# A change to a kernel

A Trainium2 kernel in raw Bass. Each change is traced through the code before it is run; then its result is given, and at the end why.

## The inputs

From the reference program:

~~~python
D_MODEL = 1024
BATCH = 1
SEQ = 512
DEPTH = 1
CHUNK = 64
M_HEADS = 4
M_HEAD_DIM = D_MODEL // M_HEADS
M_WIDTH = M_HEADS * M_HEAD_DIM
CONV_K = 4
SGU_BLOCK = 128
SGU_GROUPS = 4
SGU_WIDTH = D_MODEL
SGU_GROUP_DIM = SGU_WIDTH // SGU_GROUPS
D_FF = 2816
PROJ_SIZES = (M_WIDTH, M_WIDTH, M_WIDTH, M_WIDTH, M_HEADS, M_HEADS, 2 * SGU_WIDTH, D_MODEL, D_MODEL)
N_PROJ = 4 * M_WIDTH + 2 * M_HEADS + 2 * SGU_WIDTH + 2 * D_MODEL
RMS_EPS = 1e-6
LN_EPS = 1e-5
HEAD_DIM = 64
N_SB_HEADS = 8
N_DIFF_HEADS = 4
N_DIFF_MAPS = 2 * N_DIFF_HEADS
SB_WIDTH = N_SB_HEADS * HEAD_DIM
DIFF_V_DIM = 2 * HEAD_DIM
DIFF_WIDTH = N_DIFF_HEADS * DIFF_V_DIM
DIFF_QK_WIDTH = N_DIFF_MAPS * HEAD_DIM
MIX_WIDTH = SB_WIDTH + DIFF_WIDTH
IN_PROJ_WIDTH = 3 * SB_WIDTH + 2 * DIFF_QK_WIDTH + DIFF_WIDTH
CONV_WIDTH = 3
PLE_DIM = 256
N_BUCKETS = 32
MAX_DISTANCE = 128
Q_BLOCK = 128
EPS = 1e-6
_drawn_inputs = setup_inputs
def setup_inputs(seed=0):
    out = dict(first_inputs(seed))
    for name, value in second_inputs(seed + 1).items():
        if name != "x":
            out[name + "_2"] = value
    return out
def setup_inputs(seed=0):
    import zlib
    import numpy as np
    out = dict(_drawn_inputs(seed))
    spreads = {}
    factors = {'mlstm_conv_b': 8.0,
     'mlstm_b_igate': 64.0,
     'mlstm_head_norm_g': 3.185,
     'sgu_norm_g': 3.767,
     'sgu_norm_b': 23.429,
     'ffn2_norm_g': 2.813,
     'lambda_q1_2': 6.979,
     'lambda_k1_2': 5.922,
     'lambda_q2_2': 180.032,
     'conv_b_2': 4.588,
     'g_ple_2': 7.865,
     'lambda_k2_2': 64.0}
    for name, (base, spread) in spreads.items():
        noise = np.random.default_rng([zlib.crc32(name.encode()), seed]).standard_normal(out[name].shape)
        drawn = base * np.exp(spread * noise) if base else spread * noise
        out[name] = __import__('jax').numpy.asarray(drawn.astype(out[name].dtype))
    for name, factor in factors.items():
        out[name] = (out[name] * factor).astype(out[name].dtype)
    return out
~~~

## The kernel

This version passes the check below. Parts that the changes do not touch are left out, as marked.

~~~python
from contextlib import ExitStack
import numpy as np
import concourse.bass as bass
from concourse import mybir
F32 = mybir.dt.float32
F32R = mybir.dt.float32r
ALU = mybir.AluOpType
ACT = mybir.ActivationFunctionType
AXX = mybir.AxisListType.X
OFF = [0, 512, 1024, 896]
ROFF = [896, 1024, 512, 0]
NEG = -1.0e30
NLE = "natural_log_exp_and_others"
NU = 312
MIX_ORDER = [("qk", 1), ("og", 0), ("og", 1), ("qk", 2), ("og", 2), ("og", 3), ("qk", 3),
             ("og", 4), ("og", 5), ("og", 6), ("og", 7)]
AO_ORDER = [0, 4, 1, 5, 2, 6, 7, 3]
ATT_ORDER = [("qk", 0), ("v", (0, 0)), ("qk", 1), ("v", (1, 0)), ("qk", 2), ("qk", 3), ("v", (0, 1)), ("qk", 4),
             ("v", (1, 1)), ("qk", 5), ("qk", 7), ("qk", 6)]
COLS = dict(g1=0, gmix=8, g2=16, gfin=24, ghead=32, gattn=40, gffn=48, gple=56, gfin2=64,
            cw=72, cb=136, cw2=152, cb2=284, gsub=328)
NCOL = 329
GATE_AT = {
# ... lines 24 to 28 left out
MIX_AT = {
# ... lines 30 to 43 left out
ATT_AT = {
# ... lines 45 to 67 left out
AO_AT = {
# ... lines 69 to 99 left out
def make_plan():
    plan = []
    def step(*s):
        plan.append(s)
    def shorts(text):
        for s in short_steps(text):
            plan.append(s)
    def split(u):
        if u < NU:
            step("split", u)
    def pair(st, p, u, at=None, evac=(), freed=None):
        for half in range(2):
            split(u + half + 2)
            for kk in range(4):
# ... lines 114 to 121 left out
                shorts((at or {}).get((u + half, kk), ""))
    def tgroup(st, c, u, extra=None):
        for uu in range(4):
            split(u + uu + 2)
            for kk in range(2):
                for i in range(4):
                    step("tg", st, c, u + uu, uu, kk, i)
                    for s in (extra or {}).get((uu, kk, i), ()):
                        step(*s)
    def ffn(f, gen, gnext, u, held, at, hook=None):
        waiting = []
        late = f == "c"
# ... lines 134 to 212 left out
    for kind, n in MIX_ORDER:
# ... lines 214 to 243 left out
    for kind, n in ATT_ORDER:
# ... lines 245 to 323 left out
    def __init__(self, sem, plan, **emits):
        self.sem, self.count = sem, {}
        for kind, *args in plan:
            if kind in emits:
                for key in emits[kind](*args):
                    key = key if isinstance(key, tuple) else (key,)
                    assert key not in self.count, key
                    self.count[key] = len(self.count) + 1
    def at(self, *key):
        return self.sem, self.count[key]
def build(nc, D, out):
    ctx = ExitStack()
    with ctx:
        _build(nc, D, out, ctx)
def _build(nc, D, out, ctx):
    plan = make_plan()
    def sem(name):
        return ctx.enter_context(nc.semaphore(name))
    def sb(name, shape, dt=F32, stack=None):
        return (stack or ctx).enter_context(nc.sbuf_tensor(name, shape, dt))
    cols = sb("cols", [128, NCOL])
    rc = sb("rc", [128, 8])
    gfa = sb("gfa", [128, 8])
    lamt = sb("lamt", [128, 8])
    eps6 = sb("eps6", [128, 1])
    eps5 = sb("eps5", [128, 1])
    rcs = sb("rcs", [128, 4, 4])
    sb("pad", [128, 88])
    x = sb("x", [128, 8, 512])
    xh = sb("xh", [128, 8, 512], F32R)
    xl = sb("xl", [128, 8, 512], F32R)
    wraw = sb("wraw", [128, 3, 1024])
    wh = sb("wh", [128, 3, 1024], F32R)
    wl = sb("wl", [128, 3, 1024], F32R)
    R = sb("R", [128, 512])
    R1 = sb("R1", [128, 512])
    ssq = sb("ssq", [128, 512])
    ssg = sb("ssg", [128, 512])
    ones = sb("ones", [128, 128])
    onesr = sb("onesr", [128, 128], F32R)
    ident = sb("ident", [128, 128])
    psum = ctx.enter_context(nc.psum_tensor("psum", [128, 4096], F32))
    def ffn_mem(tag, stack):
        sb(f"fpad{tag}", [128, 128], F32, stack)
        return (sb(f"hh{tag}", [128, 22, 512], F32R, stack), sb(f"hl{tag}", [128, 22, 512], F32R, stack),
                sb(f"ft{tag}", [128, 7, 512], F32, stack))
    tabs = ExitStack()
    hha, hla, tmpa = ffn_mem("a", tabs)
    oh = sb("oh", [32, 640], F32, tabs)
    rbt = sb("rbt", [32, 8], F32, tabs)
    e8 = sb("e8", [8, 640], F32, tabs)
    lr = sb("lr", [1, 4, 64], F32, tabs)
    tabs.close()
    mix = ExitStack()
    vh = sb("vh", [128, 4, 1024], F32R, mix)
    vl = sb("vl", [128, 4, 1024], F32R, mix)
    rows = sb("rows", [4, 2, 512], F32, mix)
    rowr = sb("rowr", [36, 2, 512], F32R, mix)
    sel = sb("sel", [36, 4, 128], F32R, mix)
    tmpm = sb("tmpm", [128, 4, 512], F32, mix)
    ccol = sb("ccol", [128, 32], F32, mix)
    bif = sb("bif", [4, 2], F32, mix)
    sb("mpad", [128, 88], F32, mix)
    sg = ExitStack()
    mg = sb("mg", [128, 8, 512], F32, sg)
# ... lines 389 to 410 left out
    at = ExitStack()
# ... lines 412 to 414 left out
    aq = sb("aq", [128, 3, 4, 512], F32R, at)
# ... lines 416 to 434 left out
    kxT = nc.dram_tensor("spill", [128, 8, 512], F32).ap()
    mgd = nc.dram_tensor("mgd", [128, 8, 512], F32).ap()
    e8d = nc.dram_tensor("e8d", [8, 640], F32).ap()
    e8r = nc.dram_tensor("e8r", [8, 128, 640], F32).ap()
# ... lines 439 to 444 left out
    PARTS = ((0, slice(0, 256)), (1, slice(0, 256)), (0, slice(256, 1024)), (1, slice(256, 1024)))
    HH, HL, TMP = dict(a=hha, b=hhb, c=hhc), dict(a=hla, b=hlb, c=hlc), dict(a=tmpa, b=tmpb, c=tmpc)
    hn = mo_ = x
    def bank(i):
        return psum[:, 512 * i:512 * i + 512]
    def col(name, j=0):
        return cols[:, COLS[name] + j:COLS[name] + j + 1]
    def tm(i):
        return tmpm[:, i, :] if i < 4 else tm2[:, i - 4, :]
    def em(h):
        return (R1 if h % 2 else ssg)[:, :]
    def quad(ap):
        return ap.rearrange("p (i t) -> p i t", i=4)
    def wide(c):
        return c.unsqueeze(2).to_broadcast([128, 4, 128])
    eye4 = ident[:, :].unsqueeze(1).to_broadcast([128, 4, 128])
    def pair_banks(st, p):
        if st in "abc":
# ... lines 463 to 474 left out
    def down_bank(j):
        return (j + 2) % 6
    EDGES = (128, 129, 136, 137, 234, 235)
    TG_BANKS = {("zv", 0): (4, 5, 0, 1), ("zv", 1): (2, 3, 7, 4), ("v", 0): (2, 3, 4, 5), ("v", 1): (6, 7, 0, 1)}
    PP_BANKS = (4, 5, 0, 1, 4, 5, 0, 1)
    RS_BANK = dict(g1=6, gmix=6, g2=6, gffn=6, gple=2)
    SV_BANKS = (7, 6)
    U0 = dict(a=0, b=138, c=236)
    QK_ORDER = [n for kind, n in ATT_ORDER if kind == "qk"]
    slot_of = {n: i % 3 for i, n in enumerate(QK_ORDER)}
    q_before = {n: (QK_ORDER[i - 3] if i >= 3 else None) for i, n in enumerate(QK_ORDER)}
    CHAINS = [[("S", 0, 0), ("S", 2, 0), ("D", 3), ("S", 4, 1), ("D", 7), ("S", 6, 1)],
              [("S", 0, 1), ("D", 1), ("S", 2, 1), ("S", 4, 0), ("D", 5), ("S", 6, 0)]]
    ctx_of = {h: c for c in range(2) for h in CHAINS[c]}
    head_before = {h: (CHAINS[c][i - 1] if i else None) for c in range(2) for i, h in enumerate(CHAINS[c])}
    bias_loads = {("D", 3): 1, ("D", 7): 2, ("D", 1): 1, ("D", 5): 2}
    MIX_PAIRS = [p for kind, n in MIX_ORDER for p in ([("qk", n, 0), ("qk", n, 1)] if kind == "qk" else [("og", n)])]
    QK_UNIT, u = {}, 204
    for kind, n in ATT_ORDER:
        if kind == "qk":
            QK_UNIT[n] = u
        u += 2
    att_before = {}
    last = None
    for kind, n in ATT_ORDER:
        att_before[kind, n] = last
        if (kind, n) != ("v", (0, 0)):
            last = (kind, n)
    def sig(name, **emits):
        return Sig(sem(name), plan, **emits)
    s_unit = sem("s_unit")
    s_wh, s_wl = sem("s_wh"), sem("s_wl")
    def unit_done(u):
        return s_unit, u + 1
    edge_p = sig("s_edge_p", pair=lambda st, p, u, half, kk: [(u, kk)] if u in EDGES and kk < 3 else [])
    def x_read(u, n):
        u += n // 4
        return edge_p.at(u, n % 4) if n % 4 < 3 else unit_done(u)
    def wh_done(u):
        return s_wh, u + 3
    def wl_done(u):
        return s_wl, u + 3
    s_w = [sem(f"s_w{i}") for i in range(3)]
    s_w0 = [sem(f"s_w0{i}") for i in range(2)] + s_w[0:2]
    s_par, s_g1 = sem("s_par"), sem("s_g1")
    s_x = [sem(f"s_x{j}") for j in range(8)]
    s_tb = sem("s_tb")
    s_misc, s_bif, s_spill, s_mg, s_p = (sem(n) for n in ("s_misc", "s_bif", "s_spill", "s_mg", "s_p"))
    s_mgb = [sem(f"s_mgb{j}") for j in range(8)]
    s_back = [sem(f"s_back{i}") for i in range(2)]
    s_b8 = [sem(f"s_b8{i}") for i in range(2)]
    s_out = [sem(f"s_out{j}") for j in range(8)]
    s_const = sem("s_const")
    xs_hi = sig("s_xs_hi", xs=lambda g, j: [(g, j)])
    xs_lo = sig("s_xs_lo", xs=lambda g, j: [(g, j)])
    sq = sig("s_sq", sq=lambda g, j: [(g, j)] if g == "g1" and j else [] if g == "g1" else
             [(g, j, "m"), (g, j)] if j else [(g, j)])
    sq1_a = sig("s_sq1_a", sq=lambda g, j: [j] if g == "g1" else [])
    sg_a = sig("s_sg_a", sg=lambda j: [j])
    sg_g = sig("s_sg_g", sg=lambda j: [j] if j else [])
    rs_p = sig("s_rs_p", rs=lambda g, i: {0: [(g, "cs")], 3: [(g, "sp")]}.get(i, []))
    rs_a = sig("s_rs_a", rs=lambda g, i: {1: [(g, "sqrt")], 4: [(g, "R")]}.get(i, []))
    rs_d = sig("s_rs_d", rs=lambda g, i: ({1: [(g, "rec")], 2: [(g, "diag")]} if g == "gmix"
                                          else {2: [(g, "R")]}).get(i, []))
    def three(f, p, plain, conv):
        return [(f, p, n) for n in (conv if f == "c" else plain)]
    ffn_d = sig("s_ffn_d", evac=lambda f, p: three(f, p, ["t"], ["t", "tv", "g1", "g2", "v1", "v2"]),
                fin=lambda f, p: [(f, p, "m"), (f, p, "l")])
    ffn_a = sig("s_ffn_a", evac=lambda f, p: three(f, p, ["act"], ["yg", "yv", "act"]),
                fin=lambda f, p: [(f, p, "h")])
    down_p = sig("s_down_p", down=lambda f, j, k, u: [(f, j)] if k == 21 and (22 * j + k) % 8 != 7 else [])
    down_d = sig("s_down_d", dnev=lambda f, j: [(f, j)] if f == "c" else [(f, j, "t"), (f, j)])
    tab_p = sig("s_tab_p", tab=lambda i: {1: ["e8"], 3: ["lr"]}.get(i, []))
    tab_a = sig("s_tab_a", tab=lambda i: {2: ["e0", "e1"], 4: ["exp"]}.get(i, []))
    tab_d = sig("s_tab_d", tab=lambda i: {2: ["lr"], 4: ["sum", "sub", "lam", "gs"]}.get(i, []))
    tab_g = sig("s_tab_g", tab=lambda i: {2: ["neg"]}.get(i, []))
    mix_g = sig("s_mix_g", mix=lambda: ["sel0", "sel", "zero", "wm", "on4"])
# ... lines 552 to 599 left out
    aq_d = sig("s_aq_d", aqev=lambda n, c: [(n, c, "s"), (n, c)])
# ... lines 601 to 604 left out
    def keys(table):
        return lambda *a: [(*a[:-1], n) for n in table.get(a[-1], [])]
    S_p = sig("s_S_p", S2=lambda n: [(n, b, k) for k in ("q2", "q0") for b in (1, 0)], S=keys({0: ["q2", "q0"], 5: ["c2", "c0"], 9: ["av"]}))
# ... lines 608 to 611 left out
    D_p = sig("s_D_p", D=keys({0: ["q03", "q02"], 3: ["q13", "q12"], 7: ["t0", "t1"], 10: ["av"], 12: ["cs"],
                               15: ["sp"]}))
# ... lines 614 to 624 left out
    pg_a = sig("s_pg_a", pgev=lambda j: [(j, "sig")] + [(j, "sq"), (j, "x")])
    pg_g = sig("s_pg_g", pgev=lambda j: [j] if 1 <= j < 7 else [])
    sum_p = sig("s_sum_p", sum=lambda i: ["sp"] if i else [])
    end_a = sig("s_end_a", last=lambda: ["ln", "R"])
    end_d = sig("s_end_d", last=lambda: [("x", j) for j in (0, 1, 3, 4, 6, 7)])
    end_g = sig("s_end_g", last=lambda: [("x", j) for j in (2, 5)])
    END_ORDER = (2, 0, 1, 3, 4, 5, 6, 7)
    def down_done(f, j):
        n = 22 * j + 21
        return unit_done(U0[f] + 44 + n // 8) if n % 8 == 7 else down_p.at(f, j)
    def pp_done(j):
        return unit_done(304 + j // 4) if j % 4 == 3 else pp_p.at(j)
    def head_free(h):
        return S_a.at(*h[1:], "o") if h[0] == "S" else D_a.at(h[1], "R")
    def bank67_free(before, c):
        kind, n = before
        return aq_d.at(n, c, "s") if kind == "qk" else av_d.at(*n, 2 * c + 1)
    def mo_done(k):
        return [S_a.at(2 * k, a, "o") for a in range(2)] if k < 4 else [D_d.at(2 * (k - 4) + 1, "o")]
    def part(e, i):
        u, r = PARTS[i]
        e.dma_start(wraw[:, u, r], units[u][:, r]).then_inc(s_w0[i], 16)
    block = ctx.enter_context(nc.Block())
    @block.sync
    def _(e):
        def load(u):
            e.dma_start(wraw[:, u % 3, :], units[u]).then_inc(s_w[u % 3], 16)
        for kind, *a in plan:
            if kind == "init":
                for j in range(8):
                    e.dma_start(x[:, j, :], D["xT"][:, j, :]).then_inc(s_x[j], 16)
                    if j == 1:
                        part(e, 3)
                    if j == 3:
                        load(2)
            elif (kind == "split" or (kind == "split0" and a[0] >= 2)) and \
                    (u := a[0] if kind == "split" else a[0] - 2) + 3 < NU:
                e.wait_ge(*wl_done(u))
                load(u + 3)
            elif kind == "last":
                for n, j in enumerate(END_ORDER):
                    if n % 2:
                        e.wait_ge(*(end_g if j in (2, 5) else end_d).at("x", j))
                        e.dma_start(out[:, j, :], x[:, j, :]).then_inc(s_out[j], 16)
                for j in END_ORDER:
                    e.wait_ge(s_out[j], 16)
    @block.scalar
    def _(e):
        table = [None]
        def act(dst, src, func, **kw):
            if func in (ACT.Exp, ACT.Ln):
                if table[0] != NLE:
                    e.preload_act_table_set(NLE)
                table[0] = NLE
            elif func not in (ACT.Copy, ACT.Identity, ACT.Square, ACT.Abs):
                table[0] = func
            return e.activation(dst, src, func, **kw)
        for kind, *a in plan:
            if kind == "init":
                e.dma_start(cols[:, 0:8], D["cols"][:, 0:8]).then_inc(s_g1, 16)
                for i in range(3):
                    part(e, i)
            elif kind == "split0":
                u, r = PARTS[a[0]]
                e.wait_ge(s_w0[a[0]], 16)
                act(wh[:, u, r], wraw[:, u, r], ACT.Copy).then_inc(s_wh, 1)
            elif kind == "sq" and a[0] == "g1":
                j = a[1]
                act(tmpa[:, j - 1, :] if j else ssq[:, :], x[:, j, :], ACT.Square).then_inc(sq1_a.sem, 1)
            elif kind == "split":
                u, = a
# ... lines 696 to 741 left out
            elif kind == "rs":
                g, i = a
                bk = bank(RS_BANK[g])
                if i == 1:
                    e.wait_ge(*rs_p.at(g, "cs"))
                    dst, src = (rc[:, 0:4], bk[:, 0:4]) if g == "gmix" else (R[:, :], bk)
                    act(dst, src, ACT.Sqrt, bias=eps6[:, 0:1], scale=1.0 / 1024).then_inc(rs_a.sem, 1)
                elif i == 4:
                    e.wait_ge(*rs_p.at(g, "sp"))
# ... lines 751 to 841 left out
            elif kind == "H":
# ... lines 843 to 857 left out
                elif s == 7:
# ... lines 859 to 862 left out
                    e.wait_ge(*h_p.at(h, "num"))
                    e.wait_ge(s_spill, 16)
                    act(hn[:, 2 * h, :], bank(0), ACT.Copy).then_inc(h_a.sem, 1)
            elif kind == "T":
# ... lines 867 to 883 left out
            elif kind == "nm":
# ... lines 885 to 891 left out
                elif i in (3, 6):
                    n, dst = ("R", R) if i == 3 else ("R1", R1)
                    e.wait_ge(*nm_p.at(n))
                    act(dst[:, :], bk, ACT.Copy).then_inc(nm_a.sem, 1)
            elif kind == "aqev":
                n, c = a
                t = tma[:, (2 * QK_ORDER.index(n) + c) % 3, :]
                e.wait_ge(*aq_d.at(n, c, "s"))
                m = q_before[n]
                if m is not None:
                    if m % 2:
                        e.wait_ge(*D_p.at(m, "q12"))
                    else:
                        e.wait_ge(*S_p.at(m, 0, "q0"))
                        e.wait_ge(*S_p.at(m, 1, "q0"))
                act(aq[:, slot_of[n], 2 * c, :], t, ACT.Copy).then_inc(aq_a.sem, 1)
            elif kind == "avev":
                m, half, c, u = a
# ... lines 910 to 915 left out
            elif kind == "S":
# ... lines 917 to 922 left out
                if s == 1:
                    for i, r in enumerate(parts):
                        e.wait_ge(*S_p.at(n, b, ("q2", "q0")[i]))
                        act(t[:, r], ps[:, r], ACT.Abs).then_inc(S_a.sem, 1)
                        e.wait_ge(*S_a.at(n, b, f"ab{i}"))
                        act(t[:, r], t[:, r], ACT.Exp, scale=-1.0).then_inc(S_a.sem, 1)
# ... lines 929 to 934 left out
                elif s == 6:
                    for i, r in enumerate(parts):
                        e.wait_ge(*S_p.at(n, b, ("c2", "c0")[i]))
                        act(z[:, r], ps[:, r], ACT.Exp).then_inc(S_a.sem, 1)
                elif s == 7:
                    for i, r in enumerate(parts):
                        e.wait_ge(*S_g.at(n, b, ("m2", "m0")[i]))
                        e.wait_ge(*S_p.at(n, b, "c0"))
                        act(hh[:, r], z[:, r], ACT.Copy).then_inc(S_a.sem, 1)
                elif s == 10:
                    e.wait_ge(*S_p.at(n, b, "av"))
                    e.wait_ge(s_spill, 32)
                    act(mo_[pp, n // 2, :], ps[pp, 0:512], ACT.Copy).then_inc(S_a.sem, 1)
            elif kind == "D":
                n, s = a
# ... lines 950 to 959 left out
                elif s == 8:
                    for i, r in enumerate((slice(0, 512), slice(512, 1280))):
                        e.wait_ge(*D_p.at(n, f"t{i}"))
                        act(hh[:, r], ps[:, r], ACT.Copy).then_inc(D_a.sem, 1)
                elif s == 11:
                    e.wait_ge(*D_p.at(n, "av"))
                    e.wait_ge(s_spill, 32)
                    act(mo_[:, 4 + n // 2, :], ps[:, 0:512], ACT.Copy).then_inc(D_a.sem, 1)
                    act(pm[0][:, 0:512], ps[:, 0:512], ACT.Square).then_inc(D_a.sem, 1)
                elif s == 13:
                    sc = mx[:, 20:24]
# ... lines 971 to 974 left out
                elif s == 16:
                    e.wait_ge(*D_p.at(n, "sp"))
                    act(pm[0][:, 0:512], ps[:, 512:1024], ACT.Copy).then_inc(D_a.sem, 1)
            elif kind == "psplit":
                k, = a
# ... lines 980 to 996 left out
            elif kind == "last":
                e.wait_ge(*sum_p.at("sp"))
                act(R1[:, :], bank(3), ACT.Ln, bias=eps6[:, 0:1], scale=1.0 / 1024).then_inc(end_a.sem, 1)
                e.wait_ge(*end_a.at("ln"))
                act(R1[:, :], R1[:, :], ACT.Exp, scale=-0.5).then_inc(end_a.sem, 1)
                for n, j in enumerate(END_ORDER):
                    if n % 2 == 0:
# ... lines 1004 to 1006 left out
    def _(e):
        def mul(dst, p, q):
            return e.tensor_tensor(dst, p, q, ALU.mult)
        def stt(dst, p, s, q, op0, op1):
            return e.scalar_tensor_tensor(out=dst, in0=p, scalar=s, in1=q, op0=op0, op1=op1)
        def low(dst, src, hi):
            return e.tensor_tensor(dst, src, hi.bitcast(F32), ALU.subtract)
        for kind, *a in plan:
# ... lines 1015 to 1094 left out
            elif kind == "tab" and a[0] == 4:
# ... lines 1096 to 1100 left out
                e.wait_ge(*tab_d.at("sub"))
                e.tensor_scalar(lamt[:, 5:6], lamt[:, 4:5], 0.8 - 0.6, None, ALU.subtract).then_inc(tab_d.sem, 1)
                e.tensor_scalar(lamt[:, 6:7], col("gsub"), 1.0 - (0.8 - 0.6), None, ALU.mult).then_inc(tab_d.sem, 1)
            elif kind == "zvev":
                c, i = a
                e.wait_ge(*zv_a.at(c, i))
                e.bn_stats(bst[:, i, 6 * c:6 * c + 6], zv[:, i, 512 * c:512 * c + 512]).then_inc(zv_d.sem, 1)
            elif kind == "ws":
                e.wait_ge(*ws_a.at("h"))
                low(wsl[:, :], wsr[:, :], wsh[:, :]).then_inc(ws_d.sem, 1)
                for k in range(8):
                    e.tensor_scalar(wif[:, k, :], wif[:, k, :], col("gmix", k), None, ALU.mult).then_inc(ws_d.sem, 1)
                e.wait_ge(*mix_g.at("zero"))
                sel2 = sel[:, :, :].rearrange("p h t -> p (h t)")
# ... lines 1115 to 1119 left out
            elif kind == "gmm":
                ri, rf = mg[0:4, 2, :], mg[0:4, 0, :]
                e.wait_ge(*gate_p.at("mm"))
                e.wait_ge(*rs_a.at("gmix", "R"))
                mul(ri, bank(6)[0:4, :], R[0:4, :]).then_inc(gate_d.sem, 1)
                mul(rf, bank(6)[32:36, :], R[32:36, :]).then_inc(gate_d.sem, 1)
                e.wait_ge(s_bif, 16)
                e.wait_ge(*gate_d.at("i0"))
                e.tensor_scalar(ri, ri, bif[:, 0:1], None, ALU.add).then_inc(gate_d.sem, 1)
                e.wait_ge(*gate_d.at("f0"))
                e.tensor_scalar(rf, rf, bif[:, 1:2], None, ALU.add).then_inc(gate_d.sem, 1)
            elif kind == "gate":
                i, = a
                ri, rf, rM, rm = mg[0:4, 2, :], mg[0:4, 0, :], rows[:, 0, :], rows[:, 1, :]
                if i == 1:
# ... lines 1135 to 1137 left out
                    e.wait_ge(*mix_g.at("on4"))
                    e.tensor_tensor_scan(rm, ssg[0:4, :], rf, 0.0, ALU.mult, ALU.add).then_inc(gate_d.sem, 1)
                elif i == 2:
                    e.wait_ge(*gate_d.at("F"))
# ... lines 1142 to 1219 left out
            elif kind == "H":
# ... lines 1221 to 1231 left out
                elif s == 7:
                    e.wait_ge(*h_p.at(h, "num"))
                    e.wait_ge(s_spill, 16)
                    e.tensor_copy(hn[:, 2 * h + 1, :], bank(1)).then_inc(h_d.sem, 1)
                    e.wait_ge(*h_a.at(h, "em"))
# ... lines 1237 to 1332 left out
            elif kind == "S":
# ... lines 1334 to 1337 left out
                for i, r in enumerate((slice(512, 1280), slice(0, 512))):
                    if s == 2:
                        e.wait_ge(*S_a.at(n, b, f"ln{i}"))
                        stt(t[:, r], ps[:, r], 0.0, t[:, r], ALU.max, ALU.add).then_inc(S_d.sem, 1)
                    elif s == 4:
                        e.wait_ge(*S_a.at(n, b, f"h{i}"))
# ... lines 1344 to 1347 left out
            elif kind == "D":
# ... lines 1349 to 1352 left out
                if s in (1, 4):
                    m = 0 if s == 1 else 1
                    e.wait_ge(s_b8[c], 32 * bias_loads["D", n])
                    for i in (3, 0, 1, 2):
                        w, k = 128 * (i + 1), 4 * m + i
                        r = slice(ROFF[i], ROFF[i] + w)
                        e.wait_ge(*D_p.at(n, f"q{m}3" if i == 3 else f"q{m}2"))
                        e.tensor_tensor_reduce(pm[m][:, r], ps[:, r], bb[:, m, 512 - w:512], 1.0, -3.0e38, ALU.add,
                                               ALU.max, mx[:, k:k + 1]).then_inc(D_d.sem, 1)
# ... lines 1362 to 1380 left out
                elif s == 9:
                    for i, r in enumerate((slice(0, 512), slice(512, 1280))):
                        e.wait_ge(*D_a.at(n, f"h{i}"))
                        low(ll[:, r], ps[:, r], hh[:, r]).then_inc(D_d.sem, 1)
                elif s == 13:
                    sc, r0 = mx[:, 20:24], mx[:, 16:20]
                    e.wait_ge(*D_p.at(n, "cs"))
                    e.wait_ge(*D_d.at(n, "r0"))
                    stt(sc, ps[:, 512:516], 1.0 / 128, r0, ALU.mult, ALU.mult).then_inc(D_d.sem, 1)
                    e.wait_ge(*D_d.at(n, "va"))
                    mul(sc, sc, r0).then_inc(D_d.sem, 1)
# ... lines 1392 to 1419 left out
            elif kind == "last":
                for j in (0, 1, 3, 4, 6, 7):
                    e.wait_ge(*end_a.at("R"))
                    e.wait_ge(*pg_a.at(j, "x"))
                    mul(x[:, j, :], x[:, j, :], R1[:, :]).then_inc(end_d.sem, 1)
    @block.gpsimd
    def _(e):
        for kind, *a in plan:
# ... lines 1428 to 1436 left out
            elif kind == "sq":
                g, j = a
                if g == "g1":
                    if j:
                        e.wait_ge(*xs_lo.at("g1", 7))
                        e.wait_ge(*sq1_a.at(j))
                        if j >= 2:
                            e.wait_ge(*sq.at(g, j - 1))
                        e.tensor_tensor(ssq[:, :], ssq[:, :], tmpa[:, j - 1, :], ALU.add).then_inc(sq.sem, 1)
                    continue
                if g in ("gmix", "gattn", "gple"):
# ... lines 1448 to 1453 left out
                if j == 0:
                    e.tensor_tensor(ssq[:, :], x[:, j, :], x[:, j, :], ALU.mult).then_inc(sq.sem, 1)
                else:
                    if j >= 2:
                        e.wait_ge(*sq.at(g, j - 1))
                    e.tensor_tensor(t, x[:, j, :], x[:, j, :], ALU.mult).then_inc(sq.sem, 1)
                    e.wait_ge(*sq.at(g, j, "m"))
                    e.tensor_tensor(ssq[:, :], ssq[:, :], t, ALU.add).then_inc(sq.sem, 1)
            elif kind == "sg" and a[0] >= 1:
                j, = a
                e.wait_ge(*sg_a.at(j))
                if j >= 2:
                    e.wait_ge(*sg_g.at(j - 1))
                e.tensor_tensor(ssg[:, :], ssg[:, :], tmpb[:, 5 + j % 2, :], ALU.add).then_inc(sg_g.sem, 1)
            elif kind == "tab" and a[0] == 0:
                e.dma_start(oh[:, :], D["onehot"]).then_inc(s_tb, 16)
# ... lines 1470 to 1478 left out
            elif kind == "mix":
# ... lines 1480 to 1496 left out
                e.memset(wsr[64:128, :].rearrange("p (g t) -> p g t", g=4)[:, :, 0:64], 0.0).then_inc(mix_g.sem, 1)
                e.dma_start(kxT, x[:, :, :]).then_inc(s_spill, 16)
                e.memset(ssg[0:4, :], 1.0).then_inc(mix_g.sem, 1)
            elif kind == "zuev":
                j, = a
# ... lines 1502 to 1548 left out
            elif kind == "upx":
                e.wait_ge(*ux_d.at(7))
                e.dma_start(kxT, x[:, :, :]).then_inc(s_spill, 16)
            elif kind == "S" and a[2] in (2, 6):
                n, b, s = a
# ... lines 1554 to 1563 left out
            elif kind == "D" and a[1] == "s":
# ... lines 1565 to 1568 left out
                for m in range(2):
                    src = bass.AP(e8r.tensor, (2 * (n // 2) + m) * 128 * 640 + 127, [[639, 128], [1, 512]])
                    e.dma_start(b8[:, c, m, :], src).then_inc(s_b8[c], 16)
            elif kind == "ple":
                e.wait_ge(*xs_lo.at("gple", 7))
# ... lines 1574 to 1581 left out
            elif kind == "last":
                for j in (2, 5):
                    e.wait_ge(*end_a.at("R"))
                    e.wait_ge(*pg_a.at(j, "x"))
                    e.tensor_tensor(x[:, j, :], x[:, j, :], R1[:, :], ALU.mult).then_inc(end_g.sem, 1)
    @block.tensor
    def _(e):
        def mm(dst, lhsT, rhs, start=True, stop=True, skip=False):
            return e.matmul(dst, lhsT, rhs, start=start, stop=stop, skip_group_check=skip)
        def mm3(dst, ah, al, bh, bl, start, stop, skip=False):
            mm(dst, ah, bh, start, False, skip)
            mm(dst, ah, bl, False, False, skip)
            return mm(dst, al, bh, False, stop, skip)
        def unread(b, n):
            for i in range(n):
                mm(b, onesr[:, :], onesr[:, :].unsqueeze(1).to_broadcast([128, 4, 128]))
        def col_sums(dst, src):
            for i in range(4):
                t = mm(dst[:, i:i + 1], src[:, 128 * i:128 * i + 128], ones[:, 0:1])
            return t
        def tiles(buf, u):
            return buf[:, u % 3, :].rearrange("p (t m) -> p t m", m=128)
        def wide_tiles(buf, u, t0, n):
            return buf[:, u % 3, 128 * t0:128 * (t0 + n)]
        GEN = dict(a="g1", b="g2", c="gffn", mo="mo", ao="ao", pg="gple")
        for kind, *a in plan:
# ... lines 1608 to 1694 left out
            elif kind == "rs":
                g, i = a
                bk = bank(RS_BANK[g])
                if i == 0:
                    e.wait_ge(*sq.at(g, 7))
                    (col_sums(bk, ssq) if g == "gmix" else mm(bk, ones[:, :], ssq[:, :])).then_inc(rs_p.sem, 1)
                elif i == 3:
                    e.wait_ge(*rs_d.at(g, "diag"))
                    mm(bk, ones[:, :], R[:, :]).then_inc(rs_p.sem, 1)
            elif kind == "tab" and a[0] == 1:
                e.wait_ge(s_tb, 48)
                mm(bank(6)[0:8, :], rbt[:, :], oh[:, 0:512])
                mm(bank(7)[0:8, 0:128], rbt[:, :], oh[:, 512:640]).then_inc(tab_p.sem, 1)
            elif kind == "tab" and a[0] == 3:
                e.wait_ge(*tab_d.at("lr"))
# ... lines 1710 to 1768 left out
            elif kind == "H":
                h, s = a
                z = psum[:, 0:1280]
                if s == "m":
                    if h:
                        e.wait_ge(*h_a.at(h - 1, "d"))
                    else:
                        e.wait_ge(*v_d.at(0, 0))
                        e.wait_ge(*sel_d.at("lo"))
                        e.wait_ge(*gate_d.at("rl"))
                    mm(bank(2), sel[:, h, :], rowr[:, 1, :]).then_inc(h_p.sem, 1)
                elif s == 0:
                    e.wait_ge(*h_a.at(h, "em"))
                    mm(bank(2), sel[:, h, :], rowr[:, 0, :]).then_inc(h_p.sem, 1)
                elif s == 3:
                    e.wait_ge(*q_d.at(h, 1, "l", 1))
# ... lines 1785 to 1815 left out
            elif kind == "T":
                h, s = a
                if s == 1:
                    e.wait_ge(*t_d.at(h, "add"))
                    mm(bank(7), ones[:, :], tm(4)).then_inc(t_p.sem, 1)
                elif s == 5:
                    e.wait_ge(*t_d.at(h, "sq"))
                    mm(bank(7), ones[:, :], tm(4)).then_inc(t_p.sem, 1)
            elif kind == "nm":
                i, = a
                if i == 0:
                    e.wait_ge(*sq.at("gattn", 7))
                    col_sums(bank(0), ssq)
                    e.wait_ge(*sg_g.at(7))
                    col_sums(bank(0)[:, 4:8], ssg).then_inc(nm_p.sem, 1)
                elif i == 2:
                    e.wait_ge(*nm_d.at("R"))
                    mm(bank(0), ones[:, :], R[:, :]).then_inc(nm_p.sem, 1)
                elif i == 5:
                    e.wait_ge(*nm_a.at("R"))
                    e.wait_ge(*nm_d.at("R1"))
                    mm(bank(0), ones[:, :], R1[:, :]).then_inc(nm_p.sem, 1)
            elif kind == "single":
                n, c, u, k = a
# ... lines 1840 to 1866 left out
            elif kind == "S2":
                n, = a
                q = aq[:, slot_of[n], :, :]
                e.wait_ge(*aq_d.at(n, 1))
                e.wait_ge(*av_d.at(0, 0, 3))
                e.wait_ge(*nm_a.at("R1"))
                for i in (1, 3, 2, 0):
                    for x_, y_ in ((2, 0), (2, 1), (3, 0)):
                        for b in (1, 0):
                            c = ctx_of["S", n, b]
                            o = 1536 * c + OFF[i]
                            pp = slice(64 * b, 64 * b + 64)
                            t = mm(psum[:, o:o + 512 - 128 * i], q[pp, x_, 128 * i:128 * i + 128],
                                   q[pp, y_, 128 * i:512], (x_, y_) == (2, 0) and i != 3, (x_, y_) == (3, 0), True)
                            if i in (2, 0) and (x_, y_) == (3, 0):
                                t.then_inc(S_p.sem, 1)
            elif kind == "S":
                n, b, s = a
                c = ctx_of["S", n, b]
                ps = psum[:, 1536 * c:1536 * c + 1280]
                q = aq[:, slot_of[n], :, :]
                hh, ll = ch[c], cl[c]
                pp = slice(64 * b, 64 * b + 64)
                if s == 0:
                    e.wait_ge(*aq_d.at(n, 1))
                    if head_before["S", n, b]:
                        e.wait_ge(*head_free(head_before["S", n, b]))
                    elif c == 1:
                        e.wait_ge(*av_d.at(0, 0, 3))
                    else:
                        e.wait_ge(*nm_a.at("R1"))
                    for i in (1, 3, 2, 0):
                        t = mm3(ps[:, OFF[i]:OFF[i] + 512 - 128 * i], q[pp, 2, 128 * i:128 * i + 128],
                                q[pp, 3, 128 * i:128 * i + 128], q[pp, 0, 128 * i:512], q[pp, 1, 128 * i:512],
                                i != 3, True, skip=True)
                        if i in (2, 0):
                            t.then_inc(S_p.sem, 1)
                elif s == 5:
                    if (n, b) == (6, 0):
                        unread(bank(2), 8)
                    for half, group in enumerate(((1, 3, 2), (0,))):
                        e.wait_ge(*S_d.at(n, b, f"l{half}"))
                        if (n, b, half) == (0, 1, 0):
                            e.wait_ge(*att_g.at("tri"))
                        for i in group:
                            dst = ps[:, OFF[i]:OFF[i] + 512 - 128 * i]
                            r = slice(OFF[i], OFF[i] + 512 - 128 * i)
                            mm(dst, tri[:, :], hh[:, r], False, False, True)
                            t = mm(dst, tri[:, :], ll[:, r], False, i == 3, True)
                            for j in range(i + 1, 4):
                                w = slice(OFF[j], OFF[j] + 512 - 128 * j)
                                dj = dst[:, 128 * (j - i):]
                                mm(dj, onesn[:, :], hh[:, w], False, False, True)
                                t = mm(dj, onesn[:, :], ll[:, w], False, j == 3, True)
                        t.then_inc(S_p.sem, 1)
                elif s == 9:
                    o = ps[:, 0:512]
                    if (n, b) == (6, 0):
                        unread(bank(2), 7)
                    for j in (1, 2, 3, 0):
                        e.wait_ge(*S_d.at(n, b, "x1" if j == 0 else "x0"))
                        e.wait_ge(*av_d.at(0, n // 4, j))
                        r = slice(OFF[j], OFF[j] + 512 - 128 * j)
                        w = slice(64 * (n - n % 2), 64 * (n - n % 2) + 128)
                        t = mm3(o[:, 128 * j:512], av[:, j, 0, w], avl[:, j, 0, w], hh[:, r], ll[:, r], j == 1, j == 0,
                                skip=True)
                    t.then_inc(S_p.sem, 1)
            elif kind == "D":
                n, s = a
                c, h = ctx_of["D", n], n // 2
                ps = psum[:, 1536 * c:1536 * c + 1280]
                q = aq[:, slot_of[n], :, :]
                hh, ll, pm0 = ch[c], cl[c], cz[c]
                if s in (0, 3):
                    m = 0 if s == 0 else 1
                    pp = slice(64 * m, 64 * m + 64)
                    if m == 0:
                        e.wait_ge(*aq_d.at(n, 1))
                        e.wait_ge(*head_free(head_before["D", n]))
                    else:
                        e.wait_ge(*D_d.at(n, "r02"))
                    for i in (3, 0, 1, 2):
                        w = 128 * (i + 1)
                        t = mm3(ps[:, ROFF[i]:ROFF[i] + w], q[pp, 0, 128 * i:128 * i + 128],
                                q[pp, 1, 128 * i:128 * i + 128], q[pp, 2, 0:w], q[pp, 3, 0:w], True, True)
                        if i in (3, 2):
                            t.then_inc(D_p.sem, 1)
                elif s == 7:
                    if n == 7:
                        e.wait_ge(*D_d.at(n, "r12"))
                    for j in range(4):
                        for i in range(3, j - 1, -1):
                            if n == 7 and j == 0 and i >= 2:
                                unread(bank(1), 7)
                            if j == 0 and i >= 2:
                                e.wait_ge(*D_d.at(n, "w3" if i == 3 else "w2"))
                            t = e.transpose(ps[:, OFF[j] + 128 * (i - j):OFF[j] + 128 * (i - j) + 128],
                                            pm0[:, ROFF[i] + 128 * j:ROFF[i] + 128 * j + 128], ident[:, :])
                        if j in (0, 3):
                            t.then_inc(D_p.sem, 1)
                elif s == 10:
                    o = ps[:, 0:512]
                    w = slice(128 * h, 128 * h + 128)
                    for j in range(4):
                        if j < 2:
                            e.wait_ge(*D_d.at(n, f"l{j}"))
                        e.wait_ge(*av_d.at(1, h // 2, j))
                        r = slice(OFF[j], OFF[j] + 512 - 128 * j)
                        t = mm3(o[:, 128 * j:512], av[:, j, 1, w], avl[:, j, 1, w], hh[:, r], ll[:, r], j == 0, j == 3)
                    t.then_inc(D_p.sem, 1)
                elif s == 12:
                    if n == 7:
                        unread(bank(1), 4)
                    e.wait_ge(*D_a.at(n, "sq"))
                    col_sums(ps[:, 512:1024], pm0).then_inc(D_p.sem, 1)
                elif s == 15:
                    e.wait_ge(*D_d.at(n, "dg"))
                    mm(ps[:, 512:1024], ones[:, :], pm0[:, 0:512]).then_inc(D_p.sem, 1)
            elif kind == "ao":
                p, n, u = a
# ... lines 1987 to 2027 left out
            elif kind == "sum":
# ... lines 2029 to 2032 left out
                else:
                    e.wait_ge(*pg_a.at(7, "sq"))
                    mm(bank(3), ones[:, :], tml[:, 1, :], False, True).then_inc(sum_p.sem, 1)
def _blocks(w):
    k, m = w.shape
    return w.reshape(k // 128, 128, m // 128, 128).transpose(0, 2, 1, 3)
def _units(w, order):
    b = _blocks(w)
    ks, ms = (np.array([o[i] for o in order]) for i in (0, 1))
    t = b[ks, ms].reshape(-1, 8, 128, 128).transpose(0, 2, 1, 3)
    return np.ascontiguousarray(t).reshape(-1, 128, 1024)
def _pairs(ms, ks=range(8)):
    return [(k, m) for m0, m1 in ms for k in ks for m in (m0, m1)]
def _groups(ms):
    return [(k, m) for g in ms for k in range(8) for m in range(g, g + 4)]
def _downs(nk, nm=8):
    return [(k, m) for m in range(nm) for k in range(nk)]
def _cols(v):
    return v.reshape(-1, 128).T
def _onehot():
    d = 511 - np.arange(640)
    e = np.maximum(d, 1).astype(np.float32)
    large = 16 + (np.log(e / np.float32(16)) / np.float32(np.log(8.0)) * 16).astype(np.int32)
    buck = np.where(d < 16, np.maximum(d, 0), np.minimum(large, 31))
    return (np.arange(32)[:, None] == buck[None, :]).astype(np.float32)
# ... lines 2058 to 2070 left out
    up = _pairs([(p, 22 + p) for p in range(22)])
# ... lines 2072 to 2078 left out
    for kind, n in MIX_ORDER:
# ... lines 2080 to 2082 left out
    for ks, ps in ((range(4), (0, 1)), (range(4, 8), (0, 1)), (range(8), (2, 3))):
# ... lines 2084 to 2090 left out
    for kind, n in ATT_ORDER:
# ... lines 2092 to 2099 left out
    for ks, ps in ((AO_ORDER[:4], (0, 1)), (AO_ORDER[4:], (0, 1)), (AO_ORDER, (2,)), (AO_ORDER, (3,))):
# ... lines 2101 to 2123 left out
def kernel(**inputs):
    import concourse.bacc as bacc
    from concourse.bass_utils import run_bass_kernel_spmd
    arrays = layout(inputs)
    nc = bacc.Bacc("TRN2", target_bir_lowering=False, num_devices=1)
    D = {k: nc.dram_tensor("in_" + k, v.shape, F32, kind="ExternalInput").ap() for k, v in arrays.items()}
    out = nc.dram_tensor("out_y", (128, 8, 512), F32, kind="ExternalOutput").ap()
    build(nc, D, out)
    r = run_bass_kernel_spmd(nc, [{"in_" + k: v for k, v in arrays.items()}], core_ids=[0])
    y = np.asarray(r.results[0]["out_y"])
    return np.ascontiguousarray(y.transpose(2, 1, 0)).reshape(1, 512, 1024)
~~~

## The check

Each version is built for the chip and then run in the instruction-level simulator with its race detector on. The run must end, and the outputs must be finite and agree with the reference within bounds. A version can fail by a data race, a semaphore race, a deadlock, NaN or inf, wrong values, a read of memory that it has not written, or a refusal by the build. The simulator fills memory that was never written with NaN and refuses most reads of bytes that still belong to an earlier tile.

## Change 1, to the kernel above

~~~diff
--- before.py
+++ after.py
@@ -349,16 +349,22 @@
     eps5 = sb("eps5", [128, 1])
     rcs = sb("rcs", [128, 4, 4])
     sb("pad", [128, 88])
-    x = sb("x", [128, 8, 512])
+    xs_ = ExitStack()
+    x = sb("x", [128, 8, 512], F32, xs_)
+    xs_.close()
+    xr = sb("xr", [128, 8, 512], F32R)
     xh = sb("xh", [128, 8, 512], F32R)
     xl = sb("xl", [128, 8, 512], F32R)
     wraw = sb("wraw", [128, 3, 1024])
     wh = sb("wh", [128, 3, 1024], F32R)
     wl = sb("wl", [128, 3, 1024], F32R)
     R = sb("R", [128, 512])
-    R1 = sb("R1", [128, 512])
-    ssq = sb("ssq", [128, 512])
-    ssg = sb("ssg", [128, 512])
+    rs_ = ExitStack()
+    R1 = sb("R1", [128, 512], F32, rs_)
+    ssq = sb("ssq", [128, 512], F32, rs_)
+    ssg = sb("ssg", [128, 512], F32, rs_)
+    rs_.close()
+    rr = sb("rr", [128, 3, 512], F32R)
     ones = sb("ones", [128, 128])
     onesr = sb("onesr", [128, 128], F32R)
     ident = sb("ident", [128, 128])
@@ -500,6 +506,9 @@
         att_before[kind, n] = last
         if (kind, n) != ("v", (0, 0)):
             last = (kind, n)
+    STACK = {1: (xr[:, 2, :], xr[:, 3, :], xr[:, 6, :], xr[:, 7, :]), 2: (None, None, xr[:, 6, :], xr[:, 7, :]),
+             3: (xr[:, 5, :], rr[:, 0, :], rr[:, 1, :], rr[:, 2, :]), 4: (None, None, xr[:, 6, :], xr[:, 7, :]),
+             5: (xr[:, 6, :], rr[:, 0, :], rr[:, 1, :], rr[:, 2, :])}
     def sig(name, **emits):
         return Sig(sem(name), plan, **emits)
     s_unit = sem("s_unit")
@@ -521,6 +530,7 @@
     s_tb = sem("s_tb")
     s_misc, s_bif, s_spill, s_mg, s_p = (sem(n) for n in ("s_misc", "s_bif", "s_spill", "s_mg", "s_p"))
     s_mgb = [sem(f"s_mgb{j}") for j in range(8)]
+    s_st = {(n, b): sem(f"s_st{n}{b}") for n in STACK for b in range(2) if n % 2 or b}
     s_back = [sem(f"s_back{i}") for i in range(2)]
     s_b8 = [sem(f"s_b8{i}") for i in range(2)]
     s_out = [sem(f"s_out{j}") for j in range(8)]
@@ -649,6 +659,8 @@
     def _(e):
         def load(u):
             e.dma_start(wraw[:, u % 3, :], units[u]).then_inc(s_w[u % 3], 16)
+        def copy(dst, src):
+            return e.dma_start(dst.bitcast(F32), src.bitcast(F32))
         for kind, *a in plan:
             if kind == "init":
                 for j in range(8):
@@ -661,6 +673,28 @@
                     (u := a[0] if kind == "split" else a[0] - 2) + 3 < NU:
                 e.wait_ge(*wl_done(u))
                 load(u + 3)
+            elif kind == "aqev" and a[0] in STACK and a[1] == 1:
+                n = a[0]
+                q = aq[:, slot_of[n], :, :]
+                (sh_, sl_), mh = ((q[:, 0, :], q[:, 1, :]), q[:, 2, :]) if n % 2 else ((q[:, 2, :], q[:, 3, :]), q[:, 0, :])
+                up, dn = slice(0, 64), slice(64, 128)
+                e.wait_ge(*aq_d.at(n, 1))
+                e.wait_ge(s_spill, 32)
+                if n == 2:
+                    e.wait_ge(*D_p.at(1, "q12"))
+                elif n == 4:
+                    e.wait_ge(*S_p.at(2, 1, "q0"))
+                elif n == 5:
+                    e.wait_ge(*D_p.at(3, "q12"))
+                    e.wait_ge(*S_p.at(4, 1, "q0"))
+                for b in range(2):
+                    st, mv = STACK[n][2 * b:2 * b + 2]
+                    own, other = (up, dn) if b == 0 else (dn, up)
+                    if st is not None:
+                        copy(st[own, :], sh_[own, :]).then_inc(s_st[n, b], 16)
+                        copy(st[other, :], sl_[own, :]).then_inc(s_st[n, b], 16)
+                        copy(mv[own, :], mh[own, :]).then_inc(s_st[n, b], 16)
+                        copy(mv[other, :], mh[own, :]).then_inc(s_st[n, b], 16)
             elif kind == "last":
                 for n, j in enumerate(END_ORDER):
                     if n % 2:
@@ -1895,10 +1929,18 @@
                         e.wait_ge(*av_d.at(0, 0, 3))
                     else:
                         e.wait_ge(*nm_a.at("R1"))
+                    if n in STACK and b == 1:
+                        st, mv = STACK[n][2:]
+                        e.wait_ge(s_st[n, 1], 64)
                     for i in (1, 3, 2, 0):
-                        t = mm3(ps[:, OFF[i]:OFF[i] + 512 - 128 * i], q[pp, 2, 128 * i:128 * i + 128],
-                                q[pp, 3, 128 * i:128 * i + 128], q[pp, 0, 128 * i:512], q[pp, 1, 128 * i:512],
-                                i != 3, True, skip=True)
+                        if n in STACK and b == 1:
+                            d = ps[:, OFF[i]:OFF[i] + 512 - 128 * i]
+                            mm(d, st[:, 128 * i:128 * i + 128], mv[:, 128 * i:512], i != 3, False, True)
+                            t = mm(d, q[pp, 2, 128 * i:128 * i + 128], q[pp, 1, 128 * i:512], False, True, True)
+                        else:
+                            t = mm3(ps[:, OFF[i]:OFF[i] + 512 - 128 * i], q[pp, 2, 128 * i:128 * i + 128],
+                                    q[pp, 3, 128 * i:128 * i + 128], q[pp, 0, 128 * i:512], q[pp, 1, 128 * i:512],
+                                    i != 3, True, skip=True)
                         if i in (2, 0):
                             t.then_inc(S_p.sem, 1)
                 elif s == 5:
@@ -1945,10 +1987,18 @@
                         e.wait_ge(*head_free(head_before["D", n]))
                     else:
                         e.wait_ge(*D_d.at(n, "r02"))
+                    if n in STACK:
+                        st, mv = STACK[n][2 * m:2 * m + 2]
+                        e.wait_ge(s_st[n, m], 64)
                     for i in (3, 0, 1, 2):
                         w = 128 * (i + 1)
-                        t = mm3(ps[:, ROFF[i]:ROFF[i] + w], q[pp, 0, 128 * i:128 * i + 128],
-                                q[pp, 1, 128 * i:128 * i + 128], q[pp, 2, 0:w], q[pp, 3, 0:w], True, True)
+                        if n in STACK:
+                            d = ps[:, ROFF[i]:ROFF[i] + w]
+                            mm(d, st[:, 128 * i:128 * i + 128], mv[:, 0:w], True, False)
+                            t = mm(d, q[pp, 0, 128 * i:128 * i + 128], q[pp, 3, 0:w], False, True)
+                        else:
+                            t = mm3(ps[:, ROFF[i]:ROFF[i] + w], q[pp, 0, 128 * i:128 * i + 128],
+                                    q[pp, 1, 128 * i:128 * i + 128], q[pp, 2, 0:w], q[pp, 3, 0:w], True, True)
                         if i in (3, 2):
                             t.then_inc(D_p.sem, 1)
                 elif s == 7:
~~~

### Trace

1. The diff, hunk by hunk.
 - Hunk 1: `x` is allocated on a stack that closes at once, then `xr` (F32R, same shape). `R1`, `ssq`, `ssg` likewise, then `rr` [128,3,512].
 - Hunk 2: `STACK` for n = 1..5, naming rows of `xr` and `rr`.
 - Hunk 3: eight semaphores `s_st`.
 - Hunks 4 and 5: in the sync block, a `copy` helper and a branch at `aqev` c = 1 that waits, then issues up to eight DMAs from `aq` to the `STACK` rows.
 - Hunk 6: `S` s = 0, b = 1 uses two matmuls instead of three.
 - Hunk 7: `D` s = 0 and 3 does the same.

2. Hunk 1, bytes. `x` is 8*512*4 = 16384 bytes a partition, and `xr` has the same size and is allocated right after the close, so both cover the same bytes. `R1`, `ssq`, `ssg` take 3*2048 = 6144 bytes, and so does `rr`: `rr[:,0]` = R1, `rr[:,1]` = ssq, `rr[:,2]` = ssg. The total does not grow, and `tabs`, `mix` and `at` alias memory by the same means. Space closes.

3. Hunk 6, arithmetic. For even n, `sh_`=q2, `sl_`=q3, `mh`=q0. For b = 1, own = partitions 64..127, other = 0..63. `st[own]`=q2[own], `st[other]`=q3[own], and both halves of `mv` are q0[own]. The K = 128 product is q2·q0 + q3·q0; the second matmul adds q2·q1. The old `mm3` with ah=q2, al=q3, bh=q0, bl=q1 gives the same three terms. For odd n: st = (q0,q1), mv = q2, then q0·q3, which again matches the old terms. All 128 partitions of st and mv are written, so nothing stays unwritten.

4. PSUM flags. In `S`, order 1,3,2,0: i = 1 starts bank 1 at 512..895, and i = 3 at 896..1023 goes without start as before, so it overwrites on clear bits. In `D`, each i has start on its first matmul; i = 0 (896..1023) is complete before i = 2 (512..895) starts in that bank. Can the K = 128 and K = 64 writes collide as different row tiles? The K = 64 tile lies inside the rows of the K = 128 one, so they are not disjoint row tiles, and the Trainium skill's PSUM page says matmul writes land in issue order. Settled.

5. Operands. The DMAs bitcast both sides to F32, so no dtype cast occurs; the Trainium skill's DMA page allows a cast only from GpSimd and counts a float32r destination as a cast. A [64,512] copy on the sync queue is a plain copy. The matmul reads `xr`/`rr` under F32R handles, with values already rounded by the writes into `aq`. Whether the build demands an F32R-typed producer for these bytes is not shown by a printed line.

6. Semaphores. `s_st` keys: (1,0),(1,1),(2,1),(3,0),(3,1),(4,1),(5,0),(5,1). Each receives four DMAs of 16, and PE waits for 64, the full sum, so no partial count can pass. Each is used once. For n = 2 and 4, b = 0 has `st` None, is skipped, and the `S` branch demands b = 1. Heads with n = 0, 6, 7 keep `mm3`. This leaves no semaphore race.

7. Source of the copies. `e.wait_ge(*aq_d.at(n, 1))` is the same wait that PE used for all four q rows. Can `aq` be overwritten while a DMA still reads? Slots by order 0,1,2,3,4,5,7,6: 3 replaces 0, 4 replaces 1, 5 replaces 2, 7 replaces 3, 6 replaces 4. The ACT write for n = 4 waits `D_p.at(1, "q12")`, which PE raises only after both s_st[1,·] reached 64. For n = 5 it waits both `S_p.at(2, b, "q0")`, the b = 1 one behind s_st[2,1]. Ordered.

8. Destinations, first use. All copies wait `s_spill` 32, the end of the `upx` DMA that reads `x`, which itself waits `ux_d.at(7)`. n = 1 writes rows 2,3,6,7. Writers into `mo_`: S0 row 0, D1 row 4, S2 row 1, D3 row 5, S4 row 2, D5 row 6, S6 row 3, D7 row 7. None of rows 2,3,6,7 is produced before D1's scores are read: S4 and S6 output waits on a later `av` of PE, whose matmuls complete in order.

9. Reuse. n = 2 writes rows 6,7, whose last reader is D1 m = 1; it waits `D_p.at(1, "q12")`, raised by the last i = 2 matmul. n = 4 writes 6,7 after `S_p.at(2, 1, "q0")`, i = 0 being last. n = 5 writes row 6 after `S_p.at(4, 1, "q0")` and `rr` after D3's q12. n = 3 writes row 5 and `rr`; no earlier stack user. D3 writes row 5 and D5 row 6 at s = 11, after their own reads. D7 writes row 7 after S(4,1) in the same chain.

10. Are `R1`, `ssq`, `ssg` dead by n = 3? `ssq` and `ssg` feed `col_sums` in `nm`, before R1 exists. `R1` is written at `nm` 6. If `aqev` scaled by R1 for n up to 6, the copy into `rr[:,0]` would destroy it. The vector lines for `aqev` and `ux` are left out. `R` was kept out of the aliasing, which suits R as the `aqev` scale and R1 as the `upx` one, read before s_spill reaches 32; the printed lines do not prove it. The later uses, `R1` at `last` and `ssq` from gffn on, come after PE work that follows D5.

11. Deadlock: sync now blocks weight loads behind PE. At unit U the plan does `split(U+2)`, and sync then loads U+5, so a stall at `aqev` leaves about five units in hand. The n = 2 wait needs D1 q12, which ACT already needs at aqev(4). The pairs qk2 and qk4 start at units 212 and 218, six apart, so with aqev(2,1) in unit 213 weights reach 218. The n = 4 wait needs S(2,1) q0, already needed by aqev(5): 218 against 222, four units. The n = 5 wait needs S(4,1) q0, needed by aqev(6): 222 against 226; D3 q12 is needed by aqev(7), two units on. All fit within the prefetch, if only narrowly for n = 2, and exact positions in `ATT_AT` are left out. The s_spill wait at n = 1 matches one that ACT has at S0's output; its plan place is unseen as well.

12. Weighing. Arithmetic, counts, reuse waits and flags agree. The riskiest access is the copy into `rr[:,0]` over R1, covered by `e.wait_ge(s_spill, 32)` if R1's last reader is the `upx` update. Next come the sync stall and the unseen F32R producer rule. No failure is forced by the printed lines; the forecast is that the version passes.

Verdict before the run: it passes the check (chance of passing: 72 in 100).

### Result

The version passed the check. It also gave the right result on a Trainium2 chip.

## Why change 1 passed

A near version failed with a semaphore race:

~~~text
SemaphoreRace: PE (I-12487) waits for semaphore $133 s_st1 >= 64, which can be met by SP (I-488) (incremented it to 16), SP (I-489) (incremented it to 32), SP (I-490) (incremented it to 48), SP (I-491) (incremented it to 64) and also by SP (I-492) (incremented it to 80), SP (I-493) (incremented it to 96), SP (I-494) (incremented it to 112), SP (I-495) (incremented it to 128): on hardware the wait may pass after either.
~~~

From that version to this one:

~~~diff
--- before.py
+++ after.py
@@ -531,5 +531,5 @@
     s_misc, s_bif, s_spill, s_mg, s_p = (sem(n) for n in ("s_misc", "s_bif", "s_spill", "s_mg", "s_p"))
     s_mgb = [sem(f"s_mgb{j}") for j in range(8)]
-    s_st = {n: sem(f"s_st{n}") for n in STACK}
+    s_st = {(n, b): sem(f"s_st{n}{b}") for n in STACK for b in range(2) if n % 2 or b}
     s_back = [sem(f"s_back{i}") for i in range(2)]
     s_b8 = [sem(f"s_b8{i}") for i in range(2)]
@@ -692,8 +692,8 @@
                     own, other = (up, dn) if b == 0 else (dn, up)
                     if st is not None:
-                        copy(st[own, :], sh_[own, :]).then_inc(s_st[n], 16)
-                        copy(st[other, :], sl_[own, :]).then_inc(s_st[n], 16)
-                        copy(mv[own, :], mh[own, :]).then_inc(s_st[n], 16)
-                        copy(mv[other, :], mh[own, :]).then_inc(s_st[n], 16)
+                        copy(st[own, :], sh_[own, :]).then_inc(s_st[n, b], 16)
+                        copy(st[other, :], sl_[own, :]).then_inc(s_st[n, b], 16)
+                        copy(mv[own, :], mh[own, :]).then_inc(s_st[n, b], 16)
+                        copy(mv[other, :], mh[own, :]).then_inc(s_st[n, b], 16)
             elif kind == "last":
                 for n, j in enumerate(END_ORDER):
@@ -1932,5 +1932,5 @@
                     if n in STACK and b == 1:
                         st, mv = STACK[n][2:]
-                        e.wait_ge(s_st[n], 64)
+                        e.wait_ge(s_st[n, 1], 64)
                     for i in (1, 3, 2, 0):
                         if n in STACK and b == 1:
@@ -1990,5 +1990,5 @@
                     if n in STACK:
                         st, mv = STACK[n][2 * m:2 * m + 2]
-                        e.wait_ge(s_st[n], 64 * m + 64)
+                        e.wait_ge(s_st[n, m], 64)
                     for i in (3, 0, 1, 2):
                         w = 128 * (i + 1)
~~~

The easiest place to break is the completion count. For odd n the sync engine issues eight DMAs, four per `b`, without waits between. PE reads the `b` = 0 stack for `m` = 0 after only the first four.

What keeps it right is `s_st = {(n, b): sem(...) ...}` with `e.wait_ge(s_st[n, m], 64)`: each semaphore receives exactly four increments of 16, so 64 is reached only when all four have landed.

The near version keyed by `n` alone and waited `64 * m + 64`. For `m` = 0 the message shows `s_st1 >= 64` met by I-488 to I-491, or with the counts of I-492 to I-495 in play. A copy of the second four could supply a count while one of the first four is still landing, and PE would read a stale half of `st` or `mv`. For `m` = 1 the wait was 128, the full sum.

The deciding rule is in the message, and the Trainium skill's DMA page agrees: a DMA's increment is posted by engines that finish independently, so two DMAs in flight sharing a semaphore can fill each other's count. The near version on a chip: not run.

The trace in hindsight. The forecast was right. Step 6 decided it: four DMAs of 16 per key, a wait for the full 64, "so no partial count can pass". Recounted, the keys are eight.

Some closings rested on left-out lines. Step 6's claim that n = 0 keeps `mm3` is unproved, since an `S2` path exists and its use in the plan is not printed. Step 10 guessed which factor `aqev` uses, and step 11 guessed the places of `aqev` in the plan.

The result settles the risks for this version: no deadlock, no harmful overwrite of `R1`, and no refusal over the F32R bytes written by DMA. Whether n = 0 uses `mm3` or `S2` stays open, and neither path uses the stacks.

To carry over. When one loop issues several groups of DMAs with nothing that orders a later group after the first, and a consumer waits for the first group alone, check that each group has its own semaphore and that the wait equals that semaphore's full sum.
